# A change to a kernel

A Trainium2 kernel in Tile. Each change is traced through the code before it is run; then its result is given, and at the end why.

## The inputs

From the reference program:

~~~python
D_MODEL = 1024
BATCH = 1
SEQ = 512
DEPTH = 2
N_A = DEPTH // 2
N_B = DEPTH - N_A
N_HEADS = 16
HEAD_DIM = D_MODEL // N_HEADS
CONV_W = 31
FFN_DIM = 2816
FFN_CONV_W = 3
PLE_DIM = 256
Q_BLOCK = 128
LN_EPS = 1e-5
DN_ALPHA = (2.0 * DEPTH) ** 0.25
DN_BETA = (8.0 * DEPTH) ** -0.25
DEPTH_2 = 1
HEAD_DIM_2 = 64
ROPE_DIM = HEAD_DIM_2 // 4
ROPE_THETA = 500000.0
DIFF_HEADS = 4
DIFF_V_DIM = 2 * HEAD_DIM_2
NSA_HEADS = 8
NSA_KV_HEADS = 2
NSA_GROUP = NSA_HEADS // NSA_KV_HEADS
N_BRANCH = 3
CMP_BLOCK = 32
CMP_STRIDE = 16
CMP_HIDDEN = 4 * HEAD_DIM_2
SEL_BLOCK = 64
SEL_TOP_N = 16
WINDOW = 512
D_FF = 2816
SEL_Q_CHUNK = 64
MIX_WIDTH = DIFF_HEADS * DIFF_V_DIM + NSA_HEADS * HEAD_DIM_2
IN_SIZES = (DIFF_HEADS * 2 * HEAD_DIM_2, DIFF_HEADS * 2 * HEAD_DIM_2, DIFF_HEADS * DIFF_V_DIM,
            NSA_HEADS * HEAD_DIM_2) + (NSA_KV_HEADS * HEAD_DIM_2,) * 6 + (NSA_HEADS * N_BRANCH,)
IN_WIDTH = sum(IN_SIZES)
EPS = 1e-6
NEG_INF = -1e30
FORCE_SCORE = 1e9
def setup_inputs(seed=0):
    out = dict(first_inputs(seed))
    for name, value in second_inputs(seed + 1).items():
        if name != "x":
            out[name + "_2"] = value
    return out
def setup_inputs(seed=0):
    import zlib
    import numpy as np
    out = dict(_drawn_inputs(seed))
    spreads = {}
    factors = {'a_pw1_b': 4.302,
     'a_ln_g': 4.801,
     'a_ln_b': 4.452,
     'ffn_conv_b': 6.452,
     'lambda_k2_2': 40.875,
     'cmp_pe_k_2': 25.554,
     'a_pw2_b': 3.458}
    for name, (base, spread) in spreads.items():
        noise = np.random.default_rng([zlib.crc32(name.encode()), seed]).standard_normal(out[name].shape)
        drawn = base * np.exp(spread * noise) if base else spread * noise
        out[name] = jnp.asarray(drawn.astype(out[name].dtype))
    for name, factor in factors.items():
        out[name] = (out[name] * factor).astype(out[name].dtype)
    return out
~~~

## The kernel

This version passes the check below. Parts that the changes do not touch are left out, as marked.

~~~python
import math
from contextlib import ExitStack, contextmanager
import numpy as np
import concourse.bass as bass
import concourse.tile as tile
from concourse import mybir
from concourse.masks import make_identity
from concourse._compat import with_exitstack
F32 = mybir.dt.float32
F32R = mybir.dt.float32r
BF16 = mybir.dt.bfloat16
AF = mybir.ActivationFunctionType
OP = mybir.AluOpType
AX = mybir.AxisListType
P = 128
S = 512
D = 1024
F = 2816
ND = D // P
WCOLS = 4 * 264
# ... lines 21 to 32 stand in the diff
OUT_FULL = 5
CWP = (0, 1, 0, 1)
DMAX, DMIN = 20.0, -1.3
LATE = 300
GELU = -2 * math.sqrt(2 / math.pi)
PATTERNS = {4: "zzfuufzuufuzfufu", 7: "zzfuufzuufzufzufuzfz", 0: "uufufuufuu"}
ORDER = ("n00", "n01", "n10", "n11", "t0", "n20", "n21", "t1", "n30", "t2", "n31", "t3")
REST = ("t0", "v0", "q0 free", "q2", "t0 free", "t1", "q1 free", "q3", "t1 free", "t2", "v0 free", "v1", "t2 free", "t3")
WPRIO = 400
ZM, ZN, QB = 7, (1,), 3
LATE2 = 0
CPRIO = 50
# ... lines 45 to 48 left out
CONV_W = 31
# ... lines 50 to 52 left out
A = (0, 256)
B = (256, 512)
FULL = (0, 512)
VEC = {}
def _vec_cols():
    at = 0
    for name, n in (
        ("pw1_b", 16), ("dw_w", ND * CONV_W), ("dw_b", ND), ("aln_g", ND), ("aln_b", ND),
# ... lines 61 to 65 left out
    ):
        VEC[name] = at
        at += n
    return at
NVEC = _vec_cols()
@with_exitstack
def body(ctx: ExitStack, tc: tile.TileContext, ins, outs, stop=99):
    nc = tc.nc
    PSUM = bass.MemoryType.PSUM
    cst = ctx.enter_context(tc.tile_pool(name="cst", bufs=1))
    wst = ctx.enter_context(tc.tile_pool(name="wst", bufs=3))
    wsp = ctx.enter_context(tc.tile_pool(name="wsp", bufs=NW))
    resp = ctx.enter_context(tc.tile_pool(name="res", bufs=1))
    tmp = ctx.enter_context(tc.tile_pool(name="tmp", bufs=2))
# ... lines 80 to 85 stand in the diff
    def banks(**kinds):
        with ExitStack() as es:
            for t, n in kinds.items():
                setattr(Pools, t, es.enter_context(tc.tile_pool(name=f"ps_{t}", bufs=n, space=PSUM, reuse_waits="tile")))
            yield
            for t in kinds:
                setattr(Pools, t, None)
    def bank(kind, name):
        if kind == "mm" and Pools.mx:
            Pools.mturn += 1
            if Pools.mturn % 3:
                kind = "mx"
        return getattr(Pools, kind).tile([P, S], F32, name=name, tag=kind)
    @contextmanager
    def more_weights(n, turn=0):
        with tc.tile_pool(name="wx", bufs=n, reuse_waits="tile") as Pools.more:
            Pools.extra, Pools.turn = n, turn
            yield
            Pools.extra = 0
    @contextmanager
    def dense():
        Pools.mturn = 0
        with banks(mx=4), tc.tile_pool(name="nrm", bufs=2, reuse_waits="tile") as Pools.nrm:
            yield
    def sbuf(name, side="left"):
        return tc.tile_pool(name=name, bufs=1, reuse_waits="tile", side=side)
    def mmps(name):
        return bank("mm", name)
# ... lines 114 to 117 left out
    def wstage(src, nk=8):
        w = wst.tile([P, WCOLS], F32, name="w", tag="w")
        n = nk * src.shape[-1]
        nc.sync.dma_start(w[:, :n].rearrange("p (k b) -> p k b", k=nk), src)
        return w[:, :n]
    def wsplit(w, nk=8, eng=None, place=None, gain=None):
        n = w.shape[-1]
        if gain is not None:
            wk = w.rearrange("p (k b) -> p k b", k=nk)
            nc.gpsimd.tensor_mul(wk, wk, gain.unsqueeze(2).to_broadcast([P, nk, n // nk]))
        if place:
            h, l = place
        else:
            pool = wsp if Pools.turn % (NW + Pools.extra) < NW else Pools.more
            Pools.turn += 1
            h = pool.tile([P, WCOLS], F32R, name="wh", tag="wh")
            l = pool.tile([P, WCOLS], F32R, name="wl", tag="wl")
        nc.scalar.activation(h[:, :n], w, AF.Copy)
        (eng or nc.vector).tensor_sub(l[:, :n], w, h[:, :n])
# ... lines 137 to 143 stand in the diff
            for c in (A, B):
                gemm(acc, w, xs, c, k0, start, stop)
            return
        h, l = w
        s = slice(*c)
        n = len(xs)
        for k, (xh, xl) in enumerate(xs):
            nc.tensor.matmul(acc[:, s], h[:, k0 + k, :], xh[:, s], start=start and k == 0, stop=False, **kw)
            nc.tensor.matmul(acc[:, s], h[:, k0 + k, :], xl[:, s], start=False, stop=False, **kw)
            nc.tensor.matmul(acc[:, s], l[:, k0 + k, :], xh[:, s], start=False, stop=stop and k == n - 1, **kw)
    def split(dst, src, c=FULL, eng=None):
        s = slice(*c)
        nc.scalar.activation(dst[0][:, s], src[:, s], AF.Copy)
        (eng or nc.vector).tensor_sub(dst[1][:, s], src[:, s], dst[0][:, s])
    vec = cst.tile([P, NVEC], F32, name="vec")
    nc.sync.dma_start(vec, ins["vec"])
    for name in ("f1post", "f2post"):
        g = vec[:, VEC[name]:VEC[name] + ND]
        nc.vector.tensor_scalar_mul(g, g, 0.5)
    ident = cst.tile([P, P], F32, name="ident")
    make_identity(nc, ident)
# ... lines 165 to 171 left out
    def v(name, i=0):
        return vec[:, VEC[name] + i: VEC[name] + i + 1]
    res = [resp.tile([P, S], F32, name=f"res{m}", tag=f"res{m}") for m in range(ND)]
    xs = [(resp.tile([P, S], F32R, name=f"xh{m}", tag=f"xh{m}"),
           resp.tile([P, S], F32R, name=f"xl{m}", tag=f"xl{m}")) for m in range(ND)]
    def rstd_cols(var, out):
        nc.gpsimd.tensor_tensor(out, var, neghalf[:, :2], op=OP.pow)
# ... lines 179 to 184 left out
                first(i)
            if i >= lag:
                then(i - lag)
    class LayerNorm:
        def __init__(self, ys, c):
            self.ys, self.c, self.s = ys, c, slice(*c)
# ... lines 191 to 202 stand in the diff
                yr = Pools.nrm.tile([P, 256], F32R, name="yr", tag="yr", bufs=1)
                nc.scalar.activation(yr, y, AF.Copy)
                cp = auxps("cshift")
                nc.tensor.matmul(cp[:, :256], ones_r, yr, start=True, stop=True)
                self.cs = Pools.nrm.tile([P, 256], F32, name="cs", tag="cs")
                nc.scalar.activation(self.cs, cp[:, :256], AF.Copy)
        def more(self, m, y):
            if self.n == 0:
                self.first = m
                nc.scalar.activation(self.s2, y, AF.Square)
            else:
                if self.n == 1:
                    nc.gpsimd.tensor_add(self.s1, self.ys[self.first][:, self.s], y)
                else:
                    nc.gpsimd.tensor_add(self.s1, self.s1, y)
                sq = Pools.nrm.tile([P, 256], F32, name="sq", tag="sq")
                nc.scalar.activation(sq, y, AF.Square)
                nc.vector.tensor_add(self.s2, self.s2, sq)
            self.n += 1
        def finish(self):
            tp = auxps("stat")
            for i in range(4):
                s = (self.s1, self.s2)[i // 2][:, i % 2 * P:(i % 2 + 1) * P]
# ... lines 226 to 230 left out
            nc.vector.scalar_tensor_tensor(var, mq[:, 2:4], LN_EPS, var, op0=OP.add, op1=OP.subtract)
# ... lines 232 to 235 left out
            for i in range(2):
                nc.tensor.transpose(bp[:, i * P:(i + 1) * P], mq[:, i:i + 1].to_broadcast([P, P]), ident)
            for i in range(2):
                nc.tensor.transpose(bp[:, (2 + i) * P:(3 + i) * P], rs[:, i:i + 1].to_broadcast([P, P]), ident)
            self.bc = tmp.tile([P, 2, 256], F32, name="bc", tag="bc")
            nc.scalar.activation(self.bc, bp.rearrange("p (a b) -> p a b", a=2), AF.Copy)
        def normed(self, m):
            y = self.ys[m][:, self.s]
# ... lines 244 to 246 left out
    class RMSNorm:
        def __init__(self, ys, c, eng=None):
            self.ys, self.c, self.s, self.eng = ys, c, slice(*c), eng or nc.vector
            self.s2 = Pools.nrm.tile([P, 256], F32, name="s2", tag="s2")
            self.n = 0
        def add(self, m):
            y = self.ys[m][:, self.s]
            if self.n == 0:
# ... lines 255 to 262 stand in the diff
    def rms_sums(s2, nb, i):
        tp = auxps("stat")
        for j in range(nb):
            nc.tensor.matmul(tp[:, j:j + 1], s2[:, j * P:(j + 1) * P], inv[:, i:i + 1], start=j == 0, stop=j == nb - 1,
                             skip_group_check=True)
        st = tmp.tile([P, 4], F32, name="st", tag="st")
        nc.vector.tensor_scalar(st[:, :nb], tp[:, :nb], EPS, None, op0=OP.add)
        rs = resp.tile([P, 4], F32, name="rs", tag="rs", bufs=6)
        nc.gpsimd.tensor_tensor(rs[:, :nb], st[:, :nb], neghalf[:, :nb], op=OP.pow)
        return rs
    def rms_spread(rs, nb, bc):
        bp = auxps("bcast")
        for i in range(nb):
            nc.tensor.transpose(bp[:, i * P:(i + 1) * P], rs[:, i:i + 1].to_broadcast([P, P]), ident)
        nc.scalar.activation(bc, bp[:, :nb * P], AF.Copy)
    def rms_rows(s2, nb, i, bc):
        rs = rms_sums(s2, nb, i)
        rms_spread(rs, nb, bc)
        return rs
    def rms_to_res(rn, g, after):
        bc = tmp.tile([P, 256], F32, name="rb", tag="bc")
        rn.finish(bc)
        def first(m):
            t = rn.ys[m][:, rn.s]
            nc.vector.tensor_mul(t, t, bc)
            nc.vector.scalar_tensor_tensor(res[m][:, rn.s], t, v(g, m), res[m][:, rn.s], op0=OP.mult, op1=OP.add)
# ... lines 289 to 292 left out
        bc, by = None, None
# ... lines 294 to 312 left out
        with tc.high_priority(offset=LATE if rn.c is B else 0):
# ... lines 314 to 325 left out
        with tc.high_priority(offset=LATE2 if ln.c is B else 0):
            Rows.by[ln.c] = nx.finish(Rows.bc[:, ln.s])
    def tail(src, xs, evac, norm, after, nk=8, lag=8):
        na, nb = norm(A), norm(B)
        ws = {}
        for m in range(ND - lag):
            ps = mmps("pt")
            gemm(ps, wload(src(m), nk), xs)
            evac(m, ps, FULL)
            na.add(m)
            nb.add(m)
        for n, c in ((na, A), (nb, B)):
            for m in range(ND - lag, ND):
                if c is A:
                    ws[m] = wload(src(m), nk)
                ps = mmps("pt")
                gemm(ps, ws[m], xs, c)
                evac(m, ps, c)
                n.add(m)
            after(n)
    def ln_to_x(ln, g, b):
        ln.finish()
        with in_order():
          for m in range(ND):
            y = ln.normed(m)
            LayerNorm.last = nc.scalar.activation(y, y, AF.Identity, bias=v(b, m), scale=v(g, m))
            split(xs[m], ln.ys[m], ln.c, nc.gpsimd)
    def dump():
# ... lines 354 to 412 stand in the diff
                for t in range(1, CONV_W):
                    q = cp.tile([P, 256], F32, name="q", tag="q", bufs=3)
                    nc.scalar.activation(q, hp[m][:, c[0] + t:c[1] + t], AF.Copy, scale=v("dw_w", m * CONV_W + t))
                    nc.gpsimd.tensor_add(y, y, q)
            def conv_dve(m, c):
                y = ys[m][:, c[0]:c[1]]
                nc.vector.tensor_scalar(y, hp[m][:, c[0]:c[1]], v("dw_w", m * CONV_W), v("dw_b", m),
                                        op0=OP.mult, op1=OP.add)
                for t in range(1, CONV_W):
# ... lines 422 to 450 stand in the diff
                        nc.scalar.activation(y, y, AF.Silu, bias=v("aln_b", m), scale=v("aln_g", m))
                        nc.scalar.activation(xs[m][0][:, ln.s], y, AF.Copy)
                    def then(m):
                        (nc.gpsimd if m % 2 else nc.vector).tensor_sub(xs[m][1][:, ln.s], ys[m][:, ln.s], xs[m][0][:, ln.s])
                    with in_order():
                        pipeline((first, then), ND, 3)
    def conformer_out():
# ... lines 458 to 460 left out
        tail(lambda m: ins["pw2"][m], xs, evac, lambda c: LayerNorm(res, c),
             lambda ln: ln_to_x(ln, "mix_g0", "mix_b0"))
    def ffn(i, after):
        with ExitStack() as es:
            fp = es.enter_context(sbuf("ffn"))
            pxs = []
            for k in range(2):
                pt = tmp.tile([P, S], F32, name="pt", tag="sg")
                nc.sync.dma_start(pt, ins["p"][i, k])
                px = (fp.tile([P, S], F32R, name="ph", tag="ph", bufs=2), fp.tile([P, S], F32R, name="pl", tag="pl", bufs=2))
                split(px, pt)
                pxs.append(px)
            def hidden(f, c, pu, pg, hl, last):
# ... lines 474 to 476 left out
                w0 = 3 * f
                nc.scalar.activation(ct, pg[:, a:e], AF.Identity, bias=v(f"fcb{i}", f), scale=v(f"fcw{i}", w0 + 2))
                for sh in (1, 2):
                    wt = v(f"fcw{i}", w0 + 2 - sh)
# ... lines 481 to 490 left out
            def up(f, c=FULL, st=None):
                st = {} if st is None else st
                if not st:
                    st["w"] = wload(ins["gate"][i, f]), wload(ins["up"][i, f])
                    st["last"] = fp.tile([P, 2], F32, name="last", tag="last", bufs=HEAD) if c is A else None
                    hs[f] = (fp.tile([P, S], F32R, name="hh", tag="hh", bufs=10),
                             fp.tile([P, S], F32R, name="hl", tag="hl", bufs=10))
                pg, pu = mmps("pg"), mmps("pu")
                gemm(pg, st["w"][0], xs, c)
                gemm(pu, st["w"][1], xs, c)
                hidden(f, c, pu, pg, hs[f], st["last"])
                return st
# ... lines 503 to 505 left out
            for m in range(ND):
# ... lines 507 to 509 left out
                sg = tmp.tile([P, S], F32, name="sg", tag="sg")
# ... lines 511 to 530 left out
    def sticks():
        with more_weights(2), sbuf("att") as ap:
# ... lines 533 to 537 left out
            nc.gpsimd.affine_select(out=tri, in_=neg, pattern=[[-1, P]], compare_op=OP.is_ge, fill=0.0,
                                    base=0, channel_multiplier=1)
# ... lines 540 to 544 left out
            def keep_later(t):
                nc.gpsimd.affine_select(out=t, in_=t, pattern=[[1, P]], compare_op=OP.is_ge, fill=0.0,
                                        base=-1, channel_multiplier=-1)
# ... lines 548 to 553 left out
                        qk[m] = [(ap.tile([P, S], F32R, name="ah", tag=f"{t}h", bufs=QB),
                                  ap.tile([P, S], F32R, name="al", tag=f"{t}l", bufs=QB)) for t in "qk"]
# ... lines 556 to 566 left out
            def values(m, jjs=(0, 1), st=None):
# ... lines 568 to 571 left out
                for jj in jjs:
# ... lines 573 to 583 left out
                    src = pv.rearrange("p (j a b d) -> p j a b d", j=2, a=2, b=2)
                    dst = vv[m][:, 2 * jj:2 * jj + 2]
# ... lines 586 to 594 left out
            def head(m, b):
# ... lines 596 to 621 left out
                for u, n, z in zip(UNITS, WIDTH, zs):
# ... lines 623 to 633 left out
                    ah, al = att_tile("ath"), att_tile("atl")
                    nc.vector.tensor_copy(ah[:, :n], a[:, :n])
                    nc.vector.tensor_sub(al[:, :n], a[:, :n], ah[:, :n])
                    for j, at, q0 in u:
                        w = vv[m][:, j, m % 2, 128 * b:128 * b + 128]
                        for t in (ah, al):
                            nc.tensor.matmul(pav[:, q0:], w, t[:, at:at + S - q0], start=nmm == 0, stop=nmm == 7,
# ... lines 641 to 644 left out
                nc.scalar.activation(other[rows], pav[orow], AF.Copy)
                nc.vector.tensor_add(os_[m][rows], pav[rows], other[rows])
            st = [project(0, (A,)), project(1, (A,)), values(0, (0,))]
            project(0, (B,), st[0])
            project(1, (B,), st[1])
            values(0, (1,), st[2])
            for m in range(ND):
                with tc.high_priority(offset=PRIO):
# ... lines 653 to 658 left out
            for m in range(ND):
                x = tmp.tile([P, S], F32, name="x", tag="ct")
                nc.vector.tensor_add(x, xs[m][0], xs[m][1])
                split(xs[m], os_[m])
                nc.scalar.activation(res[m], x, AF.Copy, scale=ALPHA)
    def sticks_out(after):
        def evac(m, ps, c):
# ... lines 666 to 672 stand in the diff
            hs = {}
            def up(f, c=FULL, st=None):
                st = {} if st is None else st
                s = slice(*c)
                if not st:
                    st["w"] = wload(ins[f"{n}_gate"][f]), wload(ins[f"{n}_up"][f])
                    hs[f] = (fp.tile([P, S], F32R, name="hh", tag="hh", bufs=9),
                             fp.tile([P, S], F32R, name="hl", tag="hl", bufs=9))
                pg, pu = mmps("pg"), mmps("pu")
                gemm(pg, st["w"][0], xs, c)
                gemm(pu, st["w"][1], xs, c)
                ct = tmp.tile([P, S], F32, name="ct", tag="ct")[:, :c[1] - c[0]]
                nc.vector.tensor_mul(ct, pg[:, s], Rows.bc[:, s])
                swiglu.last = nc.scalar.activation(ct, ct, AF.Silu)
                nc.gpsimd.tensor_mul(ct, ct, Rows.bc[:, s])
                nc.vector.tensor_mul(ct, ct, pu[:, s])
# ... lines 689 to 695 stand in the diff
            for k0, k1 in ((0, 6), (6, 14)):
                while f < k1 + 2:
                    up(f)
                    f += 1
                for m in range(ND):
                    po = mmps("po")
                    gemm(po, wload(ins[f"{n}_down"][m][:, k0:k1], k1 - k0), [hs[k] for k in range(k0, k1)])
                    if k0 == 0:
                        nc.scalar.activation(acc[m], po, AF.Copy)
                    else:
                        nc.vector.tensor_add(acc[m], acc[m], po)
            while f < NF:
                up(f)
                f += 1
            def evac(m, ps, c):
                c = slice(*c)
                nc.vector.tensor_add(acc[m][:, c], acc[m][:, c], ps[:, c])
            tail(lambda m: ins[f"{n}_down"][m][:, 14:22], [hs[k] for k in range(14, 22)], evac,
                 lambda c: RMSNorm(acc, c), after)
    def mixer(keep):
        with sbuf("mixa") as lp, sbuf("mixb") as mp, sbuf("mixc") as lp2, sbuf("mixd") as vp, ExitStack() as until:
            mq = until.enter_context(sbuf("mixq", "right"))
            last_keys = [tuple(lp.tile([P, S], F32R, name=f"z{t}{i}", tag=f"z{t}{i}") for t in "hl") for i in range(LK)]
            os_ = res
            with tc.issue_after(swiglu.last.ins):
# ... lines 721 to 736 left out
            nc.gpsimd.affine_select(out=negf, in_=negf, pattern=[[-1, P]], compare_op=OP.is_ge, fill=-1e30,
                                    base=0, channel_multiplier=1)
# ... lines 739 to 764 left out
            class Stream:
# ... lines 766 to 768 left out
                def later(gen, n=1):
                    Stream.waiting.append([n, gen])
                @staticmethod
                def tick(flush=False):
                    for item in list(Stream.waiting):
# ... lines 774 to 779 left out
            def step():
                if fill.wait and fill.wait not in Stream.done:
                    return False
                fill.wait = None
# ... lines 784 to 786 left out
                if isinstance(x, str):
                    fill.wait = x
# ... lines 789 to 791 left out
            def fill(us):
# ... lines 793 to 797 left out
            fill.debt, fill.wait = 0.0, None
# ... lines 799 to 812 left out
            def use(i):
# ... lines 814 to 816 left out
                for n in range(len(ready), min(i + 1 + SPLIT_AHEAD, len(specs))):
                    with tc.high_priority(offset=WPRIO if n < FIRST else 0):
                        ready.append(wsplit(loaded[n], specs[n][1], gain=specs[n][2], place=specs[n][3],
                                            eng=nc.gpsimd if specs[n][4] else None))
# ... lines 821 to 849 left out
            def rows(bs, evac, js=range(4), g0=None, kind="mm", name=None):
# ... lines 851 to 861 left out
                for j in js:
# ... lines 863 to 865 left out
                    for k in range(ND):
                        wh, wl = ws[k]
                        xh, xl = xs[k]
# ... lines 869 to 881 left out
            class Softmax:
                def __init__(self, q, k, rw):
                    self.q, self.k, self.rw = q, k, rw
                    self.parts, self.at = [], 0
                def unit(self, u, n):
                    (qh, ql), (kh, kl) = ((h[self.rw], l[self.rw]) for h, l in (self.q, self.k))
                    if not self.parts:
# ... lines 889 to 894 stand in the diff
                        qs = slice(i * P, (i + 1) * P)
                        o = z[:, at:at + w]
                        nc.tensor.matmul(o, qh[:, qs], kh[:, :w], start=at == 0, stop=False, skip_group_check=True)
                        nc.tensor.matmul(o, qh[:, qs], kl[:, :w], start=False, stop=False, skip_group_check=True)
                        nc.tensor.matmul(o, ql[:, qs], kh[:, :w], start=False, stop=False, skip_group_check=True)
                        nc.tensor.matmul(z[:, at + i * P:at + (i + 1) * P], identb, negb, start=False, stop=True,
                                         skip_group_check=True)
                    p = self.full[:, self.at:self.at + n]
                    self.at += n
                    for i, at in u:
                        nc.vector.tensor_reduce(self.mx[:, i:i + 1], z[:, at:at + (i + 1) * P], axis=AX.X, op=OP.max,
                                                negate=True)
                    for i, at in u:
                        w = slice(at, at + (i + 1) * P)
                        nc.scalar.activation(p[:, w], z[:, w], AF.Exp, bias=self.mx[:, i:i + 1],
                                             accum_out=self.sm[:, i:i + 1])
                    self.parts.append(p)
                def units(self):
                    return [lambda u=u, n=n: self.unit(u, n) for u, n in zip(QUNITS, QWIDTH)]
                def factors(self):
                    self.r = tmp.tile([P, 4], F32, name="rc", tag="rc", bufs=4)
                    nc.vector.reciprocal(self.r, self.sm)
                    return self.r
                def scale(self):
                    for u, pp in zip(QUNITS, self.parts):
                        for i, at in u:
                            w = pp[:, at:at + (i + 1) * P]
                            if i in ON_POOL:
                                nc.gpsimd.tensor_mul(w, w, self.r[:, i:i + 1].to_broadcast([P, (i + 1) * P]))
                            else:
                                nc.vector.tensor_scalar_mul(w, w, self.r[:, i:i + 1])
            class Turned:
                turn = 0
                def __init__(self, p, products):
                    self.place = {i: (pp, at) for u, pp in zip(QUNITS, p.parts) for i, at in u}
                    self.products = products
                    self.out = {}
                def turn_unit(self, u, n):
                    zt = bank("zt", "zt")
                    for j, at, q0 in u:
                        for i in range(j, 4):
                            p, pa = self.place[i]
                            to = at + i * P - q0
                            nc.tensor.transpose(zt[:, to:to + P], p[:, pa + j * P:pa + (j + 1) * P], ident)
                    if len(u) > 1:
                        ah, al = last_keys[Turned.turn % LK]
                        Turned.turn += 1
                        w = slice(P, n)
# ... lines 943 to 950 stand in the diff
                    for j, at, q0 in u:
                        self.products(j, q0, ah[:, at:at + S - q0], al[:, at:at + S - q0])
                def steps(self):
                    t = [lambda u=u, n=n: self.turn_unit(u, n) for u, n in zip(UNITS, KWIDTH)]
                    m = [lambda u=u: self.times_values(u) for u in UNITS]
                    return t, m
            def pair(h, l, bufs, pool=mp):
                return tuple(pool.tile([P, S], F32R, name=n, tag=n, bufs=bufs) for n in (h, l))
# ... lines 959 to 961 left out
            def diff_value(vd):
                vh, vl = vd
                def evac(j, pv, r):
                    nc.scalar.activation(vh[:, j], pv[:, :256], AF.Copy, scale=r)
                    nc.vector.scalar_tensor_tensor(vl[:, j], pv[:, :256], r, vh[:, j], op0=OP.mult, op1=OP.subtract)
                return evac
            def nsa_value(j, pv, r):
                src = pv[:, :256].rearrange("p (b g d) -> p b g d", b=2, g=2)
                hi, lo = vn[:, j, :, 0:4:3], vn[:, j, :, 1:3]
                nc.scalar.activation(hi, src, AF.Copy, scale=r)
                for b in range(2):
                    nc.vector.scalar_tensor_tensor(lo[:, b], src[:, b], r, hi[:, b], op0=OP.mult, op1=OP.subtract)
                if j == 3:
                    nc.vector.tensor_scalar(gates, gates, -1.0, 80.0, op0=OP.mult, op1=OP.min)
# ... lines 976 to 978 left out
            def compress(i, b, bw):
# ... lines 980 to 982 left out
                def evac(ps):
# ... lines 984 to 987 left out
                    for g in range(2):
                        src = xr[64 * g:64 * g + 64].rearrange("p (n two) -> p two n", two=2)
# ... lines 990 to 998 left out
                def offset(k0):
                    sts[k0] = tmp.tile([P, 8, 64], F32, name="st", tag="sg")
# ... lines 1001 to 1003 left out
                def parts(k0):
                    hls[k0] = hl = lp2.tile([P, 4, 2, 64], F32R, name="sthl", tag="sthl", bufs=2)
# ... lines 1006 to 1067 left out
            def compressed(q, t, out):
                zc = zps("zc")
# ... lines 1070 to 1094 left out
                zt = bank("zt", "zt")
# ... lines 1096 to 1101 left out
            def diff_job(h):
# ... lines 1103 to 1114 left out
                def use_():
# ... lines 1116 to 1124 left out
                    def norm():
                        o = os_[h]
                        nc.scalar.activation(o, pav, AF.Copy)
                        sq = tmp.tile([P, S], F32, name="osq", tag="ct")
# ... lines 1129 to 1174 left out
            def weave(job, prev, us, mark=None):
                make, use_ = job
                using, after = [], None
                if prev:
# ... lines 1179 to 1181 left out
                    using, after = [turn[0], turn[1], times[0], turn[2], times[1], times[2], end], prev[2]
                pattern = PATTERNS[len(make)]
# ... lines 1184 to 1261 left out
            def out_products():
# ... lines 1263 to 1268 left out
                for ms in OUTM:
                    cs = (A, B) if ms[0] < OUT_FULL else (A,)
# ... lines 1271 to 1284 left out
            fill.gen = products()
# ... lines 1286 to 1303 left out
            while "o3" not in Stream.done:
                step()
                Stream.tick()
            recover(3)
            while step():
                Stream.tick()
# ... lines 1310 to 1316 stand in the diff
            for m0 in range(0, full, 2):
                ps = mmps("po")
                ms = range(m0, min(m0 + 2, full))
                for m in ms:
                    o = ps[:, (m - m0) * 256:(m - m0 + 1) * 256]
                    gemm(o, w3, [tuple(t[:, s] for t in xs[3])], A, m)
                nc.vector.tensor_add(acc[:, m0:m0 + len(ms), s], acc[:, m0:m0 + len(ms), s],
                                     ps[:, :256 * len(ms)].rearrange("p (m s) -> p m s", s=256))
                for m in ms:
                    n.add(m)
            for m, w in zip(range(full, ND), ws):
                ps = mmps("po")
                for k, j in enumerate(OUT):
                    gemm(ps, w, xs[j:j + 1], c, k, start=k == 0, stop=False)
# ... lines 1331 to 1337 stand in the diff
        conformer()
        with more_weights(4):
            conformer_out()
            if stop <= 1:
                return dump()
            ffn(0, lambda ln: ln_to_x(ln, "ffn_g0", "ffn_b0"))
    if stop <= 2:
        return dump()
    with banks(z=4):
        Pools.fine = True
        sticks()
        Pools.fine = False
    with dense(), more_weights(4):
        sticks_out(lambda ln: ln_to_x(ln, "mix_g1", "mix_b1"))
        if stop <= 3:
            return dump()
        ffn(1, lambda ln: ln_then_x(ln, "ffn_g1", "ffn_b1", "f1pre"))
        if stop <= 4:
            return dump()
        swiglu("f1", lambda rn: res_then_x(rn, "f1post", None))
    if stop <= 5:
        return dump()
    keep = ExitStack()
    with banks(zt=2, z=2):
        Pools.fine = True
        out = mixer(keep)
        Pools.fine = False
    if stop == 5.5:
        return dump()
    with dense(), more_weights(4, NW):
        with keep:
# ... lines 1369 to 1375 stand in the diff
    ("mix_g0", "ln_mix_g", 0), ("mix_g1", "ln_mix_g", 1), ("mix_b0", "ln_mix_b", 0), ("mix_b1", "ln_mix_b", 1),
    ("fcw0", "ffn_conv_w", ("t", 0)), ("fcw1", "ffn_conv_w", ("t", 1)),
    ("fcb0", "ffn_conv_b", 0), ("fcb1", "ffn_conv_b", 1),
    ("ffn_g0", "ln_ffn_g", 0), ("ffn_g1", "ln_ffn_g", 1), ("ffn_b0", "ln_ffn_b", 0), ("ffn_b1", "ln_ffn_b", 1),
    ("f1pre", "ff1_norm_pre_2", None), ("f1post", "ff1_norm_post_2", None), ("mpre", "mix_norm_pre_2", None),
    ("mpost", "mix_norm_post_2", None), ("f2pre", "ff2_norm_pre_2", None), ("f2post", "ff2_norm_post_2", None),
    ("subln", "diff_subln_2", None),
)
def layout(a):
    o = {}
    def blocks(w):
        k, m = w.shape
        return np.ascontiguousarray(w.reshape(k // P, P, m // P, P).transpose(2, 1, 0, 3))
    def fm(x):
        return np.ascontiguousarray(x.T.reshape(-1, P, S))
    cols = []
    for _, src, how in VECS:
        w = a[src]
        if how == "dw":
            c = w[0].T.reshape(ND, P, CONV_W).transpose(1, 0, 2).reshape(P, -1)
        elif isinstance(how, tuple):
            c = w[how[1]].T.reshape(NF, P, 3).transpose(1, 0, 2).reshape(P, -1)
        else:
            c = w[0 if how is None else how].reshape(-1, P).T
# ... lines 1400 to 1405 stand in the diff
    for name, src in (("gate", "ffn_w_gate"), ("up", "ffn_w_up"), ("down", "ffn_w_down"),
                      ("pleg", "ple_w_gate"), ("plep", "ple_w_proj")):
        o[name] = np.stack([blocks(a[src][i]) for i in range(2)])
    o["wq"], o["wk"], o["wo"] = blocks(a["b_wq"][0]), blocks(a["kv_wk"]), blocks(a["b_wo"][0])
    o["wv"] = np.ascontiguousarray(
        a["kv_wv"].reshape(2, 4, P, 4, 256).transpose(3, 0, 2, 1, 4))
    for n, src in (("f1", "ff1"), ("f2", "ff2")):
        for t in ("gate", "up", "down"):
            o[f"{n}_{t}"] = blocks(a[f"{src}_w_{t}_2"][0])
    w = a["w_in_2"][0]
    dq, dk, dv, nq, kc, vc, ks, vs, kw, vw, gl = np.split(
        w, np.cumsum([512, 512, 512, 512, 128, 128, 128, 128, 128, 128]), axis=1)
    nq = nq.reshape(D, 2, 4, 64).transpose(0, 2, 1, 3).reshape(D, 512)
    pairs = np.r_[0:8, 16:40, 8:16, 40:64]
    dq, dk, nq, ks, kw = (t.reshape(D, -1, 64)[:, :, pairs].reshape(D, -1) for t in (dq, dk, nq, ks, kw))
    o["win"] = blocks(np.concatenate([dq, dk, nq, kc, vc, ks, kw], axis=1))
    gl = gl.reshape(D, 8, 3)
    gl = gl.transpose(0, 2, 1).reshape(D, 24)
    for name, x in (("wv0", (dv[:, :256],)), ("wv1", (dv[:, 256:],)), ("wvs", (vs, vw, gl))):
        x = np.concatenate(x, axis=1).reshape(ND, P, -1).transpose(1, 0, 2)
        for h, (k0, k1) in enumerate(KROWS[name]):
            o[f"{name}{h}"] = np.ascontiguousarray(x[:, k0:k1])
    wo = a["w_out_2"][0]
    wo = blocks(np.concatenate(
        [wo[:512], wo[512:].reshape(2, 4, 64, D).transpose(1, 0, 2, 3).reshape(512, D)], axis=0))
# ... lines 1431 to 1438 left out
    o["cw2"] = np.ascontiguousarray(np.stack(
        [np.tile(a[f"cmp_{n}_w2_2"][0].reshape(2, P, 64).transpose(1, 0, 2)[:, :, c], (1, 1, 2))
# ... lines 1441 to 1456 left out
def kernel(**inputs):
# ... lines 1458 to 1461 left out
    ins = {
# ... lines 1463 to 1471 left out
~~~

## The check

Each version is built for the chip and then run in the instruction-level simulator with its race detector on. The run must end, and the outputs must be finite and agree with the reference within bounds. A version can fail by a data race, a semaphore race, a deadlock, NaN or inf, wrong values, a read of memory that it has not written, or a refusal by the build. The simulator fills memory that was never written with NaN and refuses most reads of bytes that still belong to an earlier tile. Tile gives a tile its slot at its first write; tiles of one tag take their slots in the order in which the code first writes them, while other ready work may be reordered; a deadlock over slots is found when the kernel is built.

## Change 1, to the kernel above

~~~diff
--- before.py
+++ after.py
@@ -21,12 +21,24 @@
 NW = 4
 HEAD = 4
 PRIO = 600
+ON_PE = (4, 5, 6, 7)
+CPOOL = {(0, 256): (0, 3), (256, 512): (0,)}
+WPOOL = (1, 3, 5, 7)
+DE = "vvvv"
+DB = 3
+XB = 2
+YB = 4
+CONVP = 0
+BEH = True
+LNO = range(8)
 LK, AH, PB = 1, 3, 3
 LOAD_AHEAD, SPLIT_AHEAD = 3, 2
 GPRIO, APRIO = 400, 0
 FIRST, Y1, Y2 = 6, 3, 2
 US = 3.0
 UST = 9.0
+FREE = 4
+OPRIO, HP1, HP2 = 600, 30, 0
 XPOOL = (0, 1, 2, 3, 4, 5)
 OUT = [0, 1, 2, 4, 5, 6, 7]
 OUTM = ((0, 1), (2,), (3,), (4,), (5,), (6,), (7,))
@@ -80,6 +92,7 @@
     class Pools:
         mx = z = zt = more = nrm = None
         extra = turn = mturn = 0
+        behind = ()
         fine = False
     Pools.aux, Pools.mm = (ctx.enter_context(tc.tile_pool(name=f"ps_{t}", bufs=2, space=PSUM)) for t in ("aux", "mm"))
     @contextmanager
@@ -137,7 +150,10 @@
         return tuple(t[:, :n].rearrange("p (k b) -> p k b", k=nk) for t in (h, l))
     def wload(src, nk=8, eng=None):
         w = wstage(src, nk)
-        with tc.high_priority(offset=WPRIO):
+        with ExitStack() as es:
+            es.enter_context(tc.high_priority(offset=WPRIO))
+            for i in Pools.behind:
+                es.enter_context(tc.issue_after(i.ins))
             return wsplit(w, nk, eng)
     def gemm(acc, w, xs, c=FULL, k0=0, start=True, stop=True, **kw):
         if c is FULL and Pools.fine:
@@ -191,12 +207,15 @@
             self.s1 = Pools.nrm.tile([P, 256], F32, name="s1", tag="s1")
             self.s2 = Pools.nrm.tile([P, 256], F32, name="s2", tag="s2")
             self.n = 0
-        def add(self, m):
+        def add(self, m, sub=None):
             y = self.ys[m][:, self.s]
             if self.n == 0:
                 with tc.high_priority(offset=PRIO):
                     self.shift(y)
-            nc.vector.tensor_sub(y, y, self.cs)
+            if sub:
+                sub(y, self.cs)
+            else:
+                nc.vector.tensor_sub(y, y, self.cs)
             self.more(m, y)
         def shift(self, y):
             if self.n == 0:
@@ -255,8 +274,7 @@
                 nc.scalar.activation(self.s2, y, AF.Square)
             else:
                 sq = Pools.nrm.tile([P, 256], F32, name="sq", tag="sq")
-                nc.scalar.activation(sq, y, AF.Square)
-                self.eng.tensor_add(self.s2, self.s2, sq)
+                self.last = nc.scalar.activation(sq, y, AF.Square), self.eng.tensor_add(self.s2, self.s2, sq)
             self.n += 1
         def finish(self, bc):
             return rms_rows(self.s2, 2, 1, bc)
@@ -354,59 +372,53 @@
         for m in range(ND):
             nc.sync.dma_start(outs["out"][m], res[m])
     def conformer():
-        on_pe, on_pool = {A: (5, 6), B: (5,)}, {A: (0, 3), B: (0, 3)}
         for m in range(ND):
             nc.scalar.dma_start(res[m], ins["x"][m])
             split(xs[m], res[m])
         with more_weights(1), sbuf("conv") as cp, sbuf("convy") as yp_:
-            hp = [cp.tile([P, 30 + S], F32, name=f"hp{m}", tag=f"hp{m}") for m in range(ND)]
             ys = [yp_.tile([P, S], F32, name=f"y{m}", tag=f"y{m}") for m in range(ND)]
+            wt = cp.tile([P, len(ON_PE), 4, 36], F32, name="wt")
+            nc.sync.dma_start(wt, ins["dwt"])
+            mask = cp.tile([P, 32], F32, name="mask")
+            nc.vector.tensor_reduce(mask, ident.rearrange("p (a b) -> p b a", b=32), axis=AX.X, op=OP.add)
+            hp, yd = {}, {}
+            DENG = [nc.gpsimd if c == 'p' else nc.vector for c in DE]
             for m in range(ND):
-                nc.gpsimd.memset(hp[m][:, :30], 0.0)
                 pa, pg = mmps("pa"), mmps("pg")
                 gemm(pg, wload(ins["pw1"][8 + m]), xs)
-                gemm(pa, wload(ins["pw1"][m], eng=nc.gpsimd if m % 2 else None), xs)
+                gemm(pa, wload(ins["pw1"][m], eng=nc.gpsimd if m in WPOOL else None), xs)
                 sg = tmp.tile([P, S], F32, name="sg", tag="sg")
                 nc.scalar.activation(sg, pg, AF.Sigmoid, bias=v("pw1_b", 8 + m))
-                nc.vector.scalar_tensor_tensor(hp[m][:, 30:], pa, v("pw1_b", m), sg, op0=OP.add, op1=OP.mult)
+                if m in ON_PE:
+                    hd = cp.tile([P, 4, 136], F32, name="hd", tag="hd", bufs=2)
+                    nc.gpsimd.memset(hd[:, :, :8], 0.0)
+                    nc.vector.scalar_tensor_tensor(hd[:, :, 8:], pa.rearrange("p (n g) -> p g n", g=4), v("pw1_b", m),
+                                                   sg.rearrange("p (n g) -> p g n", g=4), op0=OP.add, op1=OP.mult)
+                    hp[m] = cp.tile([P, 4, 136], F32, name="x4", tag="x4", bufs=XB)
+                    for b in range(4):
+                        for g in range(4):
+                            nc.sync.dma_start(hp[m][32 * g:32 * g + 32, b], hd[32 * b:32 * b + 32, g])
+                else:
+                    hp[m] = cp.tile([P, 30 + S], F32, name=f"hp{m}", tag=f"hp{m}")
+                    nc.gpsimd.memset(hp[m][:, :30], 0.0)
+                    nc.vector.scalar_tensor_tensor(hp[m][:, 30:], pa, v("pw1_b", m), sg, op0=OP.add, op1=OP.mult)
                 nc.scalar.activation(res[m], res[m], AF.Identity, bias=v("pw2_b", m), scale=ALPHA)
-            def conv_pe(m, c, st=None):
-                st = {} if st is None else st
-                a0, a1 = c
-                if st:
-                    hh, hl, ds = st["h"]
-                else:
-                    hh, hl, ds = st["h"] = conv_pe_parts(m)
-                yp = mmps("yp")[:, :a1 - a0]
-                n = 0
-                for t in range(CONV_W):
-                    dh, dl = ds[t // 4]
-                    for a, b in ((dh, hh), (dh, hl), (dl, hh)):
-                        nc.tensor.matmul(yp, a[:, t % 4, :], b[:, a0 + t:a1 + t], start=n == 0, stop=n == 3 * CONV_W - 1)
-                        n += 1
-                nc.scalar.activation(ys[m][:, a0:a1], yp, AF.Identity, bias=v("dw_b", m))
-                return st
-            def conv_pe_parts(m):
-                hh = cp.tile([P, 30 + S], F32R, name="hh", tag="hh", bufs=2)
-                hl = cp.tile([P, 30 + S], F32R, name="hl", tag="hl", bufs=2)
-                nc.scalar.activation(hh, hp[m], AF.Copy)
-                nc.vector.tensor_sub(hl, hp[m], hh)
-                w0 = VEC["dw_w"] + m * CONV_W
-                wsl = vec[:, w0:w0 + CONV_W]
-                whr = cp.tile([P, CONV_W], F32R, name="whr", tag="whr")
-                wlo = cp.tile([P, CONV_W], F32, name="wlo", tag="wlo")
-                nc.scalar.activation(whr, wsl, AF.Copy)
-                nc.vector.tensor_sub(wlo, wsl, whr)
-                ds = []
-                for k0 in range(0, CONV_W, 4):
-                    nk = min(4, CONV_W - k0)
-                    ds.append([cp.tile([P, 4, P], F32R, name=t, tag=t, bufs=8) for t in ("dh", "dl")])
-                    for dst, src in zip(ds[-1], (whr.bitcast(F32), wlo)):
-                        nc.gpsimd.affine_select(
-                            out=dst[:, :nk], in_=src[:, k0:k0 + nk].unsqueeze(2).to_broadcast([P, nk, P]),
-                            pattern=[[0, nk], [-1, P]], compare_op=OP.is_equal, fill=0.0,
-                            base=0, channel_multiplier=1)
-                return hh, hl, ds
+            def conv_pe(m):
+                yp = mmps("yp")
+                i = ON_PE.index(m)
+                for b in range(4):
+                    d = cp.tile([P, 36, 32], F32, name="d", tag="d", bufs=DB)
+                    DENG[b].tensor_mul(d, mask.unsqueeze(1).to_broadcast([P, 36, 32]),
+                                       wt[:, i, b].unsqueeze(2).to_broadcast([P, 36, 32]))
+                    d = d.rearrange("p (j o) f -> p j (o f)", o=4)
+                    for j in range(9):
+                        nc.tensor.matmul(yp[:, 128 * b:128 * b + 128], d[:, j], hp[m][:, b, j:j + 128], start=j == 0, stop=j == 8)
+                z = cp.tile([P, 4, 128], F32, name="zc", tag="zc", bufs=2)
+                nc.scalar.activation(z, yp.rearrange("p (b t) -> p b t", b=4), AF.Copy)
+                yd[m] = cp.tile([P, 4, 128], F32, name="yd", tag="yd", bufs=YB)
+                for b in range(4):
+                    for o in range(4):
+                        nc.sync.dma_start(yd[m][32 * b:32 * b + 32, o], z[32 * o:32 * o + 32, b])
             def conv_pool(m, c):
                 y = ys[m][:, c[0]:c[1]]
                 nc.scalar.activation(y, hp[m][:, c[0]:c[1]], AF.Identity, bias=v("dw_b", m), scale=v("dw_w", m * CONV_W))
@@ -422,29 +434,31 @@
                     last = nc.vector.scalar_tensor_tensor(y, hp[m][:, c[0] + t:c[1] + t], v("dw_w", m * CONV_W + t), y,
                                                           op0=OP.mult, op1=OP.add)
                 return last
-            for m in on_pe[A]:
-                conv_pe(m, FULL if m in on_pe[B] else A)
+            for m in ON_PE:
+                with tc.high_priority(offset=CONVP):
+                    conv_pe(m)
             with ExitStack() as es:
                 for c in (A, B):
-                    for m in range(ND - 1):
-                        if m in on_pool[c]:
+                    for m in range(ND):
+                        if m in ON_PE:
+                            continue
+                        if m in CPOOL[c]:
                             conv_pool(m, c)
-                        elif m not in on_pe[c]:
+                        else:
                             last = conv_dve(m, c)
-                    if c is A:
+                    if c is A and BEH:
                         es.enter_context(tc.issue_after(last.ins))
             lns = {c: LayerNorm(ys, c) for c in (A, B)}
-            with tc.high_priority(offset=CPRIO):
-                for m in range(ND - 1):
-                    lns[A].add(m)
-            last = None
             for c, ln in lns.items():
-                if c is B:
-                    for m in range(ND - 1):
+                for m in LNO:
+                    if m in ON_PE:
+                        t = c[0] // 4
+                        ln.add(m, lambda y, cs: nc.vector.scalar_tensor_tensor(
+                            y.rearrange("p (t o) -> p t o", o=4), yd[m][:, :, t:t + 64].rearrange("p o t -> p t o"),
+                            v("dw_b", m), cs.rearrange("p (t o) -> p t o", o=4), op0=OP.add, op1=OP.subtract))
+                    else:
                         ln.add(m)
-                last = conv_pe(ND - 1, c, last)
                 with tc.high_priority(offset=PRIO):
-                    ln.add(ND - 1)
                     ln.finish()
                     def first(m):
                         y = ln.normed(m)
@@ -666,7 +680,7 @@
             c = slice(*c)
             nc.vector.tensor_add(res[m][:, c], res[m][:, c], ps[:, c])
         tail(lambda m: ins["wo"][m], xs, evac, lambda c: LayerNorm(res, c), after)
-    def swiglu(n, after, side="left"):
+    def swiglu(n, after, side="left", behind=()):
         with ExitStack() as es:
             ap, fp = es.enter_context(sbuf("acc", side)), es.enter_context(sbuf("swi"))
             acc = [ap.tile([P, S], F32, name=f"acc{m}", tag=f"acc{m}") for m in range(ND)]
@@ -689,7 +703,11 @@
                 nc.scalar.activation(hs[f][0][:, s], ct, AF.Copy)
                 nc.vector.tensor_sub(hs[f][1][:, s], ct, hs[f][0][:, s])
                 return st
-            st = [up(f, A) for f in range(HEAD)]
+            st = []
+            for f in range(HEAD):
+                Pools.behind = behind if f >= FREE else ()
+                st.append(up(f, A))
+            Pools.behind = ()
             for f in range(HEAD):
                 up(f, B, st[f])
             f = HEAD
@@ -889,6 +907,9 @@
                         self.mx = tmp.tile([P, 4], F32, name="mx", tag="mx", bufs=4)
                         self.sm = tmp.tile([P, 4], F32, name="sm", tag="sm", bufs=4)
                         self.full = vp.tile([P, 2 * S + 256], F32, name="p", tag="p", bufs=PB)
+                    with tc.high_priority(offset=HP1):
+                        self.unit_(u, n, qh, ql, kh, kl)
+                def unit_(self, u, n, qh, ql, kh, kl):
                     z = zps("z")
                     for i, at in u:
                         w = max((i + 1) * P, 256)
@@ -943,8 +964,9 @@
                     else:
                         ah, al = (lp2.tile([P, S], F32R, name=a, tag=a, bufs=AH) for a in ("ah", "al"))
                         w = slice(0, n)
-                    nc.scalar.activation(ah[:, w], zt[:, w], AF.Copy)
-                    nc.vector.tensor_sub(al[:, w], zt[:, w], ah[:, w])
+                    with tc.high_priority(offset=HP2):
+                        nc.scalar.activation(ah[:, w], zt[:, w], AF.Copy)
+                        nc.vector.tensor_sub(al[:, w], zt[:, w], ah[:, w])
                     self.out[u] = (ah, al)
                 def times_values(self, u):
                     ah, al = self.out[u]
@@ -1310,7 +1332,7 @@
             return out["acc"], out["w"]
     def mixer_out(acc, ws, after):
         w3 = ws.pop()
-        for c in (A, B):
+        def part(c):
             s = slice(*c)
             n = RMSNorm([acc[:, m] for m in range(ND)], c)
             full = ND if c is A else OUT_FULL
@@ -1331,7 +1353,12 @@
                 gemm(ps, w3, xs[3:4], c, m, start=False)
                 nc.scalar.activation(acc[:, m, s], ps[:, s], AF.Copy)
                 n.add(m)
-            after(n)
+            return n
+        with tc.high_priority(offset=OPRIO):
+            n = part(A)
+        mixer_out.last = n.last
+        after(n)
+        after(part(B))
     def store(rn):
         rms_to_res(rn, "f2post", (lambda m: nc.sync.dma_start(outs["out"][m][:, rn.s], res[m][:, rn.s]), lambda m: None))
     with dense():
@@ -1369,7 +1396,7 @@
             mixer_out(*out, lambda rn: res_then_x(rn, "mpost", "f2pre"))
         if stop <= 6:
             return dump()
-        swiglu("f2", store, "right")
+        swiglu("f2", store, "right", mixer_out.last)
 VECS = (
     ("pw1_b", "a_pw1_b", None), ("dw_w", "a_dw_w", "dw"), ("dw_b", "a_dw_b", None),
     ("aln_g", "a_ln_g", None), ("aln_b", "a_ln_b", None), ("pw2_b", "a_pw2_b", None),
@@ -1400,6 +1427,10 @@
         cols.append(c)
     o["vec"] = np.ascontiguousarray(np.concatenate(cols, axis=1))
     o["x"] = fm(a["x"][0])
+    w = np.pad(a["a_dw_w"][0], ((5, 3), (0, 0)))
+    at = 4 * np.arange(9)[None, :, None] + np.arange(4)[:, None, None] - np.arange(4)[None, None, :] + 3
+    w = w[at].reshape(4, 36, ND, 4, 32)[:, :, list(ON_PE)]
+    o["dwt"] = np.ascontiguousarray(w.transpose(0, 4, 2, 3, 1).reshape(P, len(ON_PE), 4, 36))
     o["pw1"] = blocks(a["a_pw1_w"][0])
     o["pw2"] = blocks(a["a_pw2_w"][0])
     o["p"] = np.stack([fm(a["p"][i, 0]) for i in range(2)])
~~~

### Trace

1. The diff, hunk by hunk.
   - Constants: `ON_PE = (4, 5, 6, 7)`, `CPOOL`, `DB`, `XB`, `YB`, `FREE`, `OPRIO`, `HP1` and others.
   - `Pools.behind = ()`. `wload` enters `issue_after` for each entry of it.
   - `LayerNorm.add` takes an optional `sub`. `RMSNorm.add` keeps `self.last`.
   - `conformer`: channel blocks 4 to 7 get a four-phase fp32 convolution on the PE with new tags `wt`, `mask`, `hd`, `x4`, `d`, `zc`, `yd`. The old `hh`/`hl`/`dh`/`dl` path goes.
   - `swiglu` takes `behind`. `Softmax.unit` is split in two under a priority. `Turned` gets priority 0.
   - `mixer_out` has its loop body as `part(c)`. `layout` adds `dwt`.

2. Does the phase layout give the right time index? `hd[:, :, 8:]` takes `"p (n g) -> p g n"`, so `hd[ch, g, 8+n]` is time 4n+g, with 8 zeros in front. The DMA `hp[m][32 * g:32 * g + 32, b]` from `hd[32 * b:32 * b + 32, g]` puts channel 32b+ci, phase g on partition 32g+ci, block b. Matmul j reads columns j..j+127, so column t is time 4(t+j-8)+g. The last, j=8, reads 8..135 of 136: in bounds.

3. Does the weight match? Output partition 32o+f, column t should be time 4t+o. With y[T] = sum w[k] h[T-30+k], the tap is k = 4j+g-o-2. The pad puts 5 rows in front, so the row is 4j+g-o+3, and `at` is exactly that, axes (g, j, o). Its minimum is 0-3+3 = 0, its maximum 32+3+3 = 38, and the padded length is 5+31+3 = 39. Taps that do not exist land on pad rows of zero. After `reshape(4, 36, ND, 4, 32)` the axes are g, (j o), m, b, ci. The transpose gives g, ci, m, b, (j o), so `wt[32g+ci, i, b, 4j+o]` holds the right tap.

4. The stationary operand: `mask[p, f]` sums `ident[p, 32a+f]` over a, which is 1 where p mod 32 = f. `d` is mask times weight, `[P, 36, 32]`, seen as `p j (o f)`. The o step is 32 and f has 32 elements, so the merge is contiguous. `d[:, j]` is [128, 128], and the contraction sums the four phases of the same channel. Correct, and both operands are plain F32.

5. Do four accumulation groups in one bank spoil each other? `start=j == 0` for b=1 clears the written bits of the whole bank. The Trainium skill's PSUM page says that only bits are cleared, not data, and group b=0 has already had its nine products. Columns 128b..128b+127 are disjoint; the matmuls start and complete in program order. No partial sum is lost.

6. The way back: `z[32o+f, b, t]` goes by DMA to `yd[32b+f, o, t]`, all sixteen (b, o) blocks. In LayerNorm, `y.rearrange("p (t o) -> p t o", o=4)` is [P, 64, 4], and `yd[m][:, :, t:t + 64]` with t = 0 for A, 64 for B becomes [P, 64, 4]. The operation is (yd + dw_b) - cs, which the old bias activation plus `tensor_sub` gave. The lambda is called inside the same loop trip, so `m` and `t` are current.

7. Is `ys[4..7]` read before this write? `add` computes `shift(y)` only at n == 0, where m is 0, written by `conv_pool`. After that `sub` writes all 256 columns, then `more` reads them. `normed` follows for all eight. Closed.

8. Is every byte of `hd` and `x4` written? Memset covers columns 0..7 of all four phases, the vector write columns 8..135. Sixteen DMAs cover 4 partition groups by 4 blocks by 136 columns. `mask` and `wt` are written whole before use. `dwt` reaches the chip through the left-out lines of `kernel`; nothing printed contradicts that.

9. Can the slots lock? `x4` has 2 slots for four tiles, and all four are written, in code order, before `conv_pe(4)`. `x4` of m=6 needs `x4` of m=4 released, which needs `yp`, whose bank comes after `pa`, `pg` of m=6 and 7.
   - `pa` of m=6 is freed by the write to `hd`. `hd` has 2 slots; m=6 takes that of m=4, whose readers fill the first `x4` slot and finish.
   - `hd` of m=7 likewise takes the slot of m=5, whose DMAs fill the second `x4`.
   - So both `pa` tiles drain without `x4` of m=6, `yp` gets its bank, the matmuls of m=4 free `x4`, and the copies for m=6 follow.

   A fifth PE block would need a third `hd` turn; there are only four. No cycle.

10. Other rotations: `d` has 3 slots; each is freed by its nine matmuls. The first three need no release, and the fourth follows b=0. `zc` is freed by its DMAs. `yd` has 4 slots for 4 tiles, held until LayerNorm B. Block B's `issue_after(last.ins)` points back to a vector instruction of half A, so it makes no loop; m=1, 2 in A guarantee `last`.

11. Space in the conv pool: removed are 16 × 2048 for `dh`/`dl`, 4 × 2168 for `hh`/`hl`, `whr` and `wlo`, and four `hp`. Added are 3 × 4608, 4 × 2176, 6 × 2048, 2304 and 128 bytes. It shrinks.

12. Operand legality: the vector write into `hd` has one PSUM input (`pa`), `sg` in SBUF. The broadcast products are SBUF only. The GpSimd memset is SBUF. Compute operands start at partition 0; the 32-partition slices are DMA only, with partitions in dim 0.

13. `mixer_out`: `part(A)`, `after`, `part(B)`, `after` is the former order. `w3` is popped once outside; `full` is set inside. `n.last` is set from the second `add` on, so it exists after eight.

14. `behind`: `f >= FREE` with f in 0..3 and FREE 4 is never true, so `Pools.behind` stays empty and `wload` acts as before.

15. `unit_` receives `qh, ql, kh, kl`; `mx`, `sm`, `full` are set on the first unit before the call, and `parts` is appended at its end. The priority moves ready work only; Tile's dependencies on `z` and `full` remain. `HP2` is 0.

16. Weighing: no index, slot or initialisation fault was found. The riskiest new access is the read of `x4` through two slots for four tiles. The two-deep `hd`, which lets `pa` of m=6 and 7 drain, closes it, and `at` with bounds 0..38 closes the values. The expected result is a pass; the remaining doubt lies in builder behaviour and the left-out `kernel` lines.

Verdict before the run: it passes the check (chance of passing: 86 in 100).

### Result

The version passed the check.

## Why change 1 passed

A near version deadlocked:

~~~text
DeadlockException: Deadlock detected!
Tile w_1951 (needed by I-1952, InstDMACopy from kernel.py::134) is waiting for a slot of tag 'w' (without tag= or offset=, a tile's tag is its name) of pool 'wst' (bufs=3); all of that tag's slots are held by w_1840, w_1877, w_1914.
Tile yd_954 (needed by I-955, InstDMACopy from kernel.py::421) is waiting for a slot of tag 'yd' (without tag= or offset=, a tile's tag is its name) of pool 'conv' (bufs=2); all of that tag's slots are held by yd_826, yd_890.
If the tiles on a line above must be live at the same time, raise bufs= for their tag or give some of them another tag.
[cut]
~~~

From that version to this one:

~~~diff
--- before.py
+++ after.py
@@ -28,5 +28,5 @@
 DB = 3
 XB = 2
-YB = 2
+YB = 4
 CONVP = 0
 BEH = True
~~~

The tightest place is the `yd` tag. `conv_pe` writes one `yd` tile for each of the four entries of `ON_PE`, and each tile is read twice: by `ln.add` for half A (`t = 0`) and for half B (`t = 64`). Half A needs all four tiles before `ln.finish()`, and only half B's subtraction frees the first. `YB = 4` gives each tile its own slot.

The near version differs only in `YB = 2`. Its message has `yd_954` waiting while `yd_826` and `yd_890` hold both slots: the third tile behind the first two. Half A cannot finish without the third. Half B's first reader needs `cs`, whose `cshift` tile comes after half A's `stat` tile in code order. `auxps` itself is left out, so which tag closes the loop is likely, not named. The printed `sq` tag does not close it: half B's subtraction, which frees a `yd` tile, uses no `sq` tile.

`w_1951` likely follows from this: staged weights for later work pile up in `wst`'s three slots.

The rules come from the check's text (one tag's tiles are first written in code order; a slot deadlock is found while building) and from the message. No program came of the near version.

On a chip. No chip run of this version is shown, and a pass in the simulator leaves that open.

The trace in hindsight. The forecast was right. Step 10 decided it, in one clause: "`yd` has 4 slots for 4 tiles, held until LayerNorm B". That is the count the near run breaks, though the step does not say why fewer slots would lock. Step 16 named the `x4` read as riskiest; the near run shows that the `yd` rotation has no slack to two slots. The pass settles in the simulator the phase indices and the weight table, and at the build the two-slot `x4` and `hd` rotation of step 9. Step 8 rested on the left-out lines of `kernel` for `dwt`, and the pass settles that too.

To carry over. When a block's outputs are all read by one pass and then again by a second pass that starts after the first ends, count the tiles live across both passes and compare with `bufs`; here four tiles need more than the two slots of the near version.
